# A change to a kernel

A Trainium2 kernel in raw Bass. Each change is traced through the code before it is run; then its result is given, and at the end why.

## The inputs

From the reference program:

~~~python
D_MODEL = 1024
BATCH = 1
SEQ = 256
DEPTH = 2
HEAD_DIM = 64
NSA_HEADS = 8
NSA_KV_HEADS = 2
NSA_GROUP = NSA_HEADS // NSA_KV_HEADS
MOBA_HEADS = 8
MIX_WIDTH = (NSA_HEADS + MOBA_HEADS) * HEAD_DIM
ROT_DIM = HEAD_DIM // 4
ROPE_THETA = 500000.0
CMP_LEN = 32
CMP_STRIDE = 16
CMP_HIDDEN = 256
SLC_BLOCK = 64
SLC_TOPN = 16
WINDOW = 512
MOBA_BLOCK = 256
MOBA_TOPK = 3
Q_BLOCK = 128
SLC_CHUNK = 128
MOBA_CHUNK = 32
D_FF = 2816
EPS = 1e-6
NEG = -1e30
FORCE_BONUS = 1e4
NSA_Q_COLS = NSA_HEADS * HEAD_DIM
NSA_KV_COLS = 3 * 2 * NSA_KV_HEADS * HEAD_DIM
NSA_GATE_COLS = NSA_HEADS * 3
MOBA_COLS = 3 * MOBA_HEADS * HEAD_DIM
IN_COLS = NSA_Q_COLS + NSA_KV_COLS + NSA_GATE_COLS + MOBA_COLS
A_HEADS = 8
IDX_HEADS = 4
IDX_DIM = 64
TOPK_MAX = 256
B_HEADS = 4
B_VDIM = 2 * HEAD_DIM
D_A = A_HEADS * HEAD_DIM
D_B = B_HEADS * B_VDIM
FFN_HIDDEN = -(-8 * D_MODEL // (3 * 256)) * 256
ROPE_THETA_2 = 10000.0
DENSE_Q_BLOCK = 128
SPARSE_Q_BLOCK = 32
POS_OFFSET_MAX = 4096
def setup_inputs(seed=0):
    out = dict(first_inputs(seed))
    for name, value in second_inputs(seed + 1).items():
        if name != "x":
            out[name + "_2"] = value
    return out
def setup_inputs(seed=0):
    import zlib
    import numpy as np
    out = dict(_drawn_inputs(seed))
    spreads = {}
    factors = {'pos_ck': 4.485,
     'norm_ffn2': 2.704,
     'a_q_norm_2': 8.0,
     'a_k_norm_2': 8.0,
     'idx_k_norm_2': 3.909,
     'b_q_norm_2': 6.398,
     'b_k_norm_2': 6.788,
     'b_subln_2': 3.718,
     'ffn_norm_2': 2.725}
    for name, (base, spread) in spreads.items():
        noise = np.random.default_rng([zlib.crc32(name.encode()), seed]).standard_normal(out[name].shape)
        drawn = base * np.exp(spread * noise) if base else spread * noise
        out[name] = __import__('jax').numpy.asarray(drawn.astype(out[name].dtype))
    for name, factor in factors.items():
        out[name] = (out[name] * factor).astype(out[name].dtype)
    return out
~~~

## The kernel

This version passes the check below. Parts that the changes do not touch are left out, as marked.

~~~python
import math
from contextlib import ExitStack
import concourse.bass as bass
from concourse import mybir
import numpy as np
ALU = mybir.AluOpType
ACT = mybir.ActivationFunctionType
AX = mybir.AxisListType
F32 = mybir.dt.float32
F32R = mybir.dt.float32r
I32 = mybir.dt.int32
P = 128
SEQ = 256
TT_ = SEQ // P
DM = 1024
KC = DM // P
DFF = 2816
FT = DFF // 256
DH = 64
DEPTH = 2
# ... lines 21 to 32 left out
U_UP, U_DOWN, U_OUT = 2 * FT, FT, 4
# ... lines 34 to 39 left out
P2_WIN = 0
# ... lines 41 to 44 left out
GAIN_FFN1, GAIN_MIX, GAIN_FFN2, GAIN_ATTN, GAIN_FFN, GAIN_FINAL = (2 * KC * k for k in range(6))
PAIRS1, PAIRS2 = 12, 8
TJ1, TJ2 = 11, 10
STAGES1, STAGES2 = 12, 14
# ... lines 49 to 67 left out
def build(nc, I, out):
    L = DEPTH
    with ExitStack() as ctx:
# ... lines 71 to 78 left out
        xn = sb("xn", [P, 2, DM])
        aT_hi = sb("aT_hi", [P, KC, SEQ], F32R)
        aT_lo = sb("aT_lo", [P, KC, SEQ], F32R)
# ... lines 82 to 112 left out
        ss = sb("ss", [P, 4])
# ... lines 114 to 140 left out
        row_gain = rg[:, :, :, :, :].rearrange("p a b c d -> p (a b c d)")[:, 0:DM]
# ... lines 142 to 152 left out
        pair_pT = (att[:, 1536:2304].rearrange("p (e n) -> p e n", e=2), xn[:, :, 0:384])
# ... lines 154 to 164 left out
        final_gain_loaded = sem("final_gain_loaded")
# ... lines 166 to 173 left out
        final_scaled = sem("final_scaled")
# ... lines 175 to 281 left out
        PARTS = ((0, 0), (0, 1), (1, 0), (1, 1))
        BANK1 = ((0, 1), (2, 3), (0, 1), (2, 3), (0, 1), (0, 1))
        STAGE_BANKS = (4, 5, 6, 7)
# ... lines 285 to 291 left out
        relu = xn[:, :, 0:384]
# ... lines 293 to 300 left out
        def _(sp):
            def load(st, p, pieces, it=0):
                sp.wait_ge(units_split, st.freed(p, it))
                assert len(pieces) == 2
                for dst, src in pieces:
                    sp.dma_start(dst, src).then_inc(loaded[st.slot(p)], 16)
# ... lines 307 to 312 left out
            def ffn_loads(st, l, p0, wg, up_off, wu, wd):
# ... lines 314 to 321 left out
                for t in range(3):
                    tile(t, p0 + 2 * t)
                with sp.Fori(0, 4) as it:
                    tile(it * 2 + 3, p0 + 6, it)
                    tile(it * 2 + 4, p0 + 8, it)
                for u in range(U_DOWN):
                    wide(st, l, p0 + U_UP + u, wd, 256 * u)
            def wide(st, l, p, w, r0):
                load(st, p, [(slot2(st, p)[:, c:c + 1, :], rows_of(w, l, r0 + P * c, 1, 0, DM)) for c in range(2)])
            def win_loads(st, l, p0, w, tiles):
                for n, (c0, m) in enumerate(tiles):
                    for j in range(2):
                        p = p0 + 2 * n + j
# ... lines 335 to 342 left out
            for name in ("norm_ffn1", "norm_mix", "norm_ffn2", "attn_norm_2", "ffn_norm_2"):
                sp.dma_start(gain_rows[at:at + L * KC, :], I[name].rearrange("l (c p) -> (l c) p", p=P))\
                    .then_inc(setup_loaded, 16)
                at += L * KC
            sp.dma_start(gain_rows[at:at + KC, :], I["norm_final"].rearrange("(c p) -> c p", p=P))\
# ... lines 348 to 350 left out
            for l in range(L):
# ... lines 352 to 379 left out
            sp.dma_start(row_gain, I["norm_final"].rearrange("(a n) -> a n", a=1).broadcast_to([P, DM]))\
                .then_inc(final_gain_loaded, 16)
            for l in range(L):
                st = stream2(l)
                sp.wait_ge(c_evac, 2 * L + 1)
                sp.wait_ge(par_free, l + 1)
                at = 0
                for name, m in (("a_q_norm_2", 64), ("a_k_norm_2", 64), ("idx_k_norm_2", 64), ("b_q_norm_2", 64),
                                ("b_k_norm_2", 64), ("b_subln_2", 128), ("diff_lambda_2", 256), ("lam_init", 2)):
                    src = I[name][bass.ds(l, 1)]
                    if name == "diff_lambda_2":
                        src = src.rearrange("a b c -> a (b c)")
                    sp.dma_start(par2[:, at:at + m], src.broadcast_to([P, m])).then_inc(params2_loaded, 16)
                    at += m
                win_loads(st, l, P2_WIN, I["w_in_2"], WIN2[:2])
# ... lines 395 to 397 left out
                win_loads(st, l, P2_WIN + 4, I["w_in_2"], WIN2[2:])
# ... lines 399 to 405 left out
            for i in range(2):
                sp.wait_ge(x_ready, 2 * (7 + 2 * L) + i + 1)
# ... lines 408 to 410 left out
        def _(pool):
# ... lines 412 to 427 left out
            for l in range(L):
# ... lines 429 to 464 left out
            for l in range(L):
                def rotate2(c0, n, tabs, scale=None):
# ... lines 467 to 472 left out
                    if scale is not None:
                        pool.wait_ge(head_sq, scale[1])
# ... lines 475 to 480 left out
                    if scale is not None:
                        pool.wait_ge(head_scale, scale[1])
                        for i in range(2):
                            nc.gpsimd.tensor_tensor(a[:, i], a[:, i], lanes(scale[0][:, i, :], DH), ALU.mult)
                        nc.gpsimd.drain()
                pool.wait_ge(final_scaled, 2)
# ... lines 487 to 505 left out
                yb = xn[:, :, 512:1024].rearrange("p i (h d) -> p i h d", d=P)
                pool.wait_ge(diff_evac, l * 4 + 4)
                for i in range(2):
                    nc.gpsimd.tensor_tensor(proj2[:, i, 2884:3396], xn[:, i, 512:1024], xn[:, i, 512:1024], ALU.mult)
# ... lines 510 to 521 left out
        def _(act):
            def split(st, p, it=0, m=None, c=4):
                s = st.slot(p)
                act.wait_ge(loaded[s], st.loads(p, it))
                act.wait_ge(units_used, st.freed(p, it))
                src, dst = raw[:, s, :], w_hi[:, s, :]
                if m is not None:
                    src, dst = (a.rearrange("p (c n) -> p c n", c=c)[:, :, 0:m] for a in (src, dst))
                nc.scalar.activation(dst, src, ACT.Copy).then_inc(units_hi, 1)
            def square(X, i, dump=xn, col=0):
                act.wait_ge(x_ready, X * 2 + (i + 1))
                nc.scalar.activation(dump[:, i, :], x[:, i, :], ACT.Square, accum_out=ss[:, col + i:col + i + 1])
# ... lines 534 to 536 left out
            def root(N, m=2):
                act.wait_ge(mean_sq, N + 1)
                nc.scalar.activation(rstd[:, 0:m], ss[:, 0:m], ACT.Sqrt).then_inc(roots, 1)
                act.wait_ge(rstd_ready, N + 1)
            def turned_in(st, S, gain, X, p, banks=STAGE_BANKS):
                stage(S, gain, PARTS[:2], banks=banks)
                square(X, 0)
                split(st, p + 2)
                stage(S, gain, PARTS[2:], first=2, banks=banks)
                square(X, 1)
                squared()
                split(st, p + 3)
            def stage(S, gain=None, parts=PARTS, first=0, banks=STAGE_BANKS):
                for n, (i, g) in enumerate(parts, first):
                    act.wait_ge(stage_T, S + (n + 1))
                    bank = ps[:, banks[2 * i + g], :].rearrange("p (c t) -> p c t", c=4)
                    tok = slice(P * i, P * i + P)
                    if gain is None:
                        o = nc.scalar.activation(aT_hi[:, 4 * g:4 * g + 4, tok], bank, ACT.Copy)
                    else:
                        for c in range(4):
                            o = nc.scalar.activation(aT_hi[:, 4 * g + c, tok], bank[:, c], ACT.Copy,
                                                     scale=gain_cols[:, gain + 4 * g + c:gain + 4 * g + c + 1])
                    o.then_inc(stage_hi, 1)
            def ffn(st, F, N, p0, nxt):
                def tile(t, pt, it=0, first=False):
                    if first:
                        root(N)
                    else:
                        for j in range(2):
                            split(st, pt + 2 + j, it)
                    act.wait_ge(units_used, st.used(pt + 1, it))
                    b = pt // 2 - p0 // 2
                    for i in range(2):
                        o = nc.scalar.activation(sil[:, b % 2, i], ps[:, 2 * (b % 2) + i, 0:256], ACT.Silu,
                                                 scale=rstd[:, i:i + 1])
                    o.then_inc(silu_done, 1)
                    if not first:
                        keep(t - 1, b + 1)
                def keep(t, b):
                    act.wait_ge(g_T, F * FT + t + 1)
                    nc.scalar.activation(gT_hi[:, bass.ds(t * 2, 2), :],
                                         ps[:, 4 + b % 2, :].rearrange("p (c n) -> p c n", c=2), ACT.Copy)\
                        .then_inc(gT_hi_done, 1)
                for t in range(3):
                    tile(t, p0 + 2 * t, first=(t == 0))
                with act.Fori(0, 4) as it:
                    tile(it * 2 + 3, p0 + 6, it)
                    tile(it * 2 + 4, p0 + 8, it)
                keep(FT - 1, FT - 1)
                for u in range(U_DOWN - 2):
                    split(st, p0 + U_UP + 2 + u)
                for args in nxt:
                    split(*args)
            def tj(T, k, dst, bank, sign=1.0):
                act.wait_ge(tj_done, T + k + 1)
                nc.scalar.activation(dst, ps[:, bank, 0:dst.shape[1] * SEQ]
                                     .rearrange("p (c n) -> p c n", n=SEQ), ACT.Copy, scale=sign).then_inc(tj_act, 1)
# ... lines 595 to 598 left out
            for l in range(L):
                st = stream1(l)
                after = stream1(l + 1) if l + 1 < L else stream2(0)
# ... lines 602 to 605 left out
                turned_in(st, l * STAGES1, GAIN_FFN1 + l * KC, l * 3, P1_FFN1)
                ffn(st, l * 2, l * 3, P1_FFN1, [(st, P1_WIN), (st, P1_WIN + 1)])
                turned_in(st, l * STAGES1 + 4, GAIN_MIX + l * KC, l * 3 + 1, P1_WIN)
                T, J, O = l * TJ1, l * PAIRS1, l * 4
                def evac(n):
                    c0, m = WIN1[n]
                    act.wait_ge(tile_half, l * 6 + (n + 1))
                    dst, src = proj1[:, 0, c0:c0 + m], ps[:, BANK1[n][0], 0:m]
                    if n == 1:
                        dst, src = paired(dst), src.rearrange("p (g r d) -> p g r d", g=2, d=DH)
                    nc.scalar.activation(dst, src, ACT.Copy, scale=rstd[:, 0:1]).then_inc(proj_act, 1)
                def item(k):
                    tj(T, k, tt1[:, ITEM1[k]:ITEM1[k] + 2, :], TBANK1[k], -1.0 if k in NEGATED1 else 1.0)
                def exps(k):
                    for e in range(2):
                        act.wait_ge(pair_masked, (J + k) * 4 + (2 * e + 2))
                        for i, (c, n) in enumerate(((0, P), (P, 2 * P))):
                            nc.scalar.activation(pair_p[:, k % 2, e, c:c + n], pair_p[:, k % 2, e, c:c + n], ACT.Exp,
                                                 bias=pair_max[:, k % 2, e, i:i + 1], scale=-1.0,
                                                 accum_out=pair_sums[:, k % 2, e, i:i + 1])
# ... lines 626 to 684 left out
                nc.scalar.activation(flat_cex, flat_csc, ACT.Exp, scale=DH ** -0.5).then_inc(c_exp, 1)
# ... lines 686 to 708 left out
                probs_turned(11)
                moba_hi(1)
                split(st, P1_FFN2)
                split(st, P1_FFN2 + 1)
                turned_in(st, l * STAGES1 + 8, GAIN_FFN2 + l * KC, l * 3 + 2, P1_FFN2, banks=STAGE_BANKS_FFN2)
                m = None if l + 1 < L else WIN2[0][1]
                ffn(st, l * 2 + 1, l * 3 + 2, P1_FFN2, [(after, 0, 0, m), (after, 1, 0, m)])
            for l in range(L):
                st = stream2(l)
                B = l * STAGES2 + STAGES1 * L
# ... lines 719 to 737 stand in the diff
                else:
                    turned_in(st, B, GAIN_ATTN + l * KC, l * 2 + 7, P2_WIN)
                    root(N)
                def win_split(n, j):
                    split(st, P2_WIN + 2 * n + j, 0, WIN2[n][1])
                def evac(n):
                    c0, m = WIN2[n]
                    act.wait_ge(tile_half, l * 11 + (12 + n + 1))
                    nc.scalar.activation(proj2[:, 0, c0:c0 + m], ps[:, BANK2[n][0], 0:m], ACT.Copy,
                                         scale=rstd[:, 0:1]).then_inc(proj_act, 1)
                    act.wait_ge(units_used, st.used(P2_WIN + 2 * n + 1))
                    nc.scalar.activation(proj2[:, 1, c0:c0 + m], ps[:, BANK2[n][1], 0:m], ACT.Copy,
                                         scale=rstd[:, 1:2]).then_inc(tile_done, 1)
                def head_squares(q):
                    n, c0, m0, _ = HEAD_NORMS[q]
                    nc.scalar.drain()
                    if q != 0:
                        nc.scalar.activation(squares2.rearrange("p (i n) -> p i n", i=2),
                                             proj2[:, :, c0:c0 + 512], ACT.Square).then_inc(head_sq, 1)
                    else:
                        for i in range(2):
                            nc.scalar.activation(squares2[:, 64 * i:64 * i + 64], proj2[:, i, c0:c0 + DH], ACT.Square,
                                                 accum_out=ms[:, m0 + i:m0 + i + 1])
# ... lines 761 to 769 left out
                def index_relu(h):
# ... lines 771 to 773 left out
                    nc.scalar.activation(relu[:, h % 2, :], ps[:, 4 + h % 2, 0:384], ACT.Relu, scale=DH ** -0.5)\
                        .then_inc(idx_relu, 1)
                def exps(k):
                    for e in range(2):
                        act.wait_ge(pair_masked, (J + k) * 4 + (2 * e + 2))
                        for i, (c, n) in enumerate(((0, P), (P, 2 * P))):
                            nc.scalar.activation(pair_p[:, k % 2, e, c:c + n], pair_p[:, k % 2, e, c:c + n], ACT.Exp,
                                                 bias=pair_max[:, k % 2, e, i:i + 1], scale=-1.0,
                                                 accum_out=pair_sums[:, k % 2, e, i:i + 1])
# ... lines 783 to 789 left out
                def diff_out(k):
                    act.wait_ge(pair_out, J + (k + 1))
                    nc.scalar.activation(xn[:, :, 512 + P * k:512 + P * k + P],
# ... lines 793 to 840 left out
                split(st, P2_WIN + 14)
# ... lines 842 to 846 left out
                split(st, P2_WIN + 15)
# ... lines 848 to 851 left out
                split(st, P2_WIN + 16)
# ... lines 853 to 855 left out
                split(st, P2_WIN + 17)
                exps(4)
                split(st, P2_WIN + 18)
                exps(5)
                split(st, P2_WIN + 19)
# ... lines 861 to 863 left out
                split(st, P2_WIN + 20)
                exps(7)
                sparse_hi(0)
                split(st, P2_WIN + 21)
# ... lines 868 to 877 left out
                stage(B + 4, parts=((0, 1), (1, 1)), banks=STAGE_BANKS_YB)
# ... lines 879 to 882 left out
                stage(B + 6, parts=((0, 0), (1, 0)), banks=STAGE_BANKS_UP)
                split(st, P2_OUT + 1)
                split(st, P2_OUT + 2)
                stage(B + 6, parts=((0, 1), (1, 1)), first=2, banks=STAGE_BANKS_UP)
# ... lines 887 to 889 left out
                turned_in(st, B + 10, GAIN_FFN + l * KC, l * 2 + 8, P2_FFN)
                after, m = stream2(l + 1), WIN2[0][1]
                ffn(st, l + 4, l * 2 + 7, P2_FFN, [(after, 0, 0, m), (after, 1, 0, m)] if l + 1 < L else [])
        @block.vector
        def _(dve):
            V = nc.vector
            def split(st, p, it=0, m=None, c=4):
                s = st.slot(p)
                dve.wait_ge(units_hi, st.index(p, it) + 1)
                a, h, o = raw[:, s, :], w_hi[:, s, :].bitcast(F32), w_lo[:, s, :]
                if m is not None:
                    a, h, o = (v.rearrange("p (c n) -> p c n", c=c)[:, :, 0:m] for v in (a, h, o))
                V.tensor_tensor(o, a, h, ALU.subtract).then_inc(units_split, 1)
            def norm(N):
                dve.wait_ge(squares, N + 1)
                V.tensor_scalar(ss[:, 0:2], ss[:, 0:2], 1.0 / DM, EPS, ALU.mult, ALU.add).then_inc(mean_sq, 1)
                dve.wait_ge(roots, N + 1)
                V.reciprocal(rstd[:, 0:2], rstd[:, 0:2]).then_inc(rstd_ready, 1)
                V.drain()
            def two_norms(N):
                dve.wait_ge(squares, N + 1)
                V.tensor_scalar(ss[:, 2:4], ss[:, 2:4], 1.0 / DM, EPS, ALU.mult, ALU.add)
                V.tensor_scalar(ss[:, 0:2], ss[:, 0:2], 1.0 / DM, None, ALU.mult)
                V.drain()
                V.scalar_tensor_tensor(ss[:, 0:2], ss[:, 2:4], EPS, ss[:, 0:2], ALU.mult, ALU.add).then_inc(mean_sq, 1)
                dve.wait_ge(roots, N + 1)
                V.reciprocal(rstd[:, 0:4], rstd[:, 0:4]).then_inc(rstd_ready, 1)
                V.drain()
            def stage(S, gain=None, parts=PARTS, first=0, banks=STAGE_BANKS):
                for n, (i, g) in enumerate(parts, first):
                    dve.wait_ge(stage_hi, S + (n + 1))
                    bank = ps[:, banks[2 * i + g], :].rearrange("p (c t) -> p c t", c=4)
                    tok = slice(P * i, P * i + P)
                    hi = aT_hi[:, 4 * g:4 * g + 4, tok].bitcast(F32)
                    if gain is None:
                        o = V.tensor_tensor(aT_lo[:, 4 * g:4 * g + 4, tok], bank, hi, ALU.subtract)
                    else:
                        for c in range(4):
                            o = V.scalar_tensor_tensor(aT_lo[:, 4 * g + c, tok], bank[:, c],
# ... lines 929 to 935 stand in the diff
                    else:
                        dve.wait_ge(units_used, st.used(p_last))
                    for n in range(2):
# ... lines 939 to 951 stand in the diff
                    else:
                        for j in range(2):
                            split(st, pt + 2 + j, it)
                    b = pt // 2 - p0 // 2
                    dve.wait_ge(silu_done, F * FT + t + 1)
                    for i in range(2):
                        o = V.scalar_tensor_tensor(gg[:, b % 2, i], ps[:, 2 * (b % 2) + i, 256:512],
                                                   rstd[:, i:i + 1], sil[:, b % 2, i], ALU.mult, ALU.mult)
                    o.then_inc(g_ready, 1)
                    if not first:
                        keep(t - 1, b + 1)
                def keep(t, b):
                    dve.wait_ge(gT_hi_done, F * FT + t + 1)
                    V.tensor_tensor(gT_lo[:, bass.ds(t * 2, 2), :],
                                    ps[:, 4 + b % 2, :].rearrange("p (c n) -> p c n", c=2),
                                    gT_hi[:, bass.ds(t * 2, 2), :].bitcast(F32), ALU.subtract).then_inc(gT_ready, 1)
                for t in range(3):
                    tile(t, p0 + 2 * t, first=(t == 0))
                with dve.Fori(0, 4) as it:
                    tile(it * 2 + 3, p0 + 6, it)
                    tile(it * 2 + 4, p0 + 8, it)
                keep(FT - 1, FT - 1)
                for u in range(U_DOWN - 2):
# ... lines 975 to 981 stand in the diff
                                sign, None, ALU.mult).then_inc(tj_dve, 1)
            dve.sem_inc(units_split, SLOTS)
            dve.sem_inc(par_free, 1)
            dve.sem_inc(c_evac, 1)
            C1 = 6.28125
            C2 = float(np.float32(np.round((2 * math.pi - C1) * 2.0 ** 19) / 2.0 ** 19))
            C3 = float(np.float32(2 * math.pi - C1 - C2))
            MAGIC = 12582912.0
            dve.wait_ge(rope_loaded, 32)
# ... lines 991 to 1019 left out
            V.tensor_tensor(gain_cols[:, GAIN_ATTN:GAIN_ATTN + KC], gain_cols[:, GAIN_ATTN:GAIN_ATTN + KC],
                            gain_cols[:, GAIN_FINAL:GAIN_FINAL + KC], ALU.mult).then_inc(gains_ready, 1)
            V.drain()
            dve.sem_inc(x_ready, 2)
            for l in range(L):
                st = stream1(l)
                after = stream1(l + 1) if l + 1 < L else stream2(0)
                if l == 0:
                    split(st, 0)
                    split(st, 1)
                    stage(0, GAIN_FFN1, PARTS[:2])
                turned_in(st, l * STAGES1, GAIN_FFN1 + l * KC, P1_FFN1)
                ffn(st, l * 2, l * 3, l * 3, P1_FFN1, [(st, P1_WIN), (st, P1_WIN + 1)],
                    S=l * STAGES1 + 4, gain=GAIN_MIX + l * KC)
                turned_in(st, l * STAGES1 + 4, GAIN_MIX + l * KC, P1_WIN)
                for t in (kflat_hi, kflat_lo, vflat_hi, vflat_lo):
                    V.memset(t[:, 480:578].bitcast(F32), 0.0)
                T, J, O = l * TJ1, l * PAIRS1, l * 4
                def evac(n):
                    c0, m = WIN1[n]
                    dve.wait_ge(units_used, st.used(win1_unit(n) + 1))
                    dst, src = proj1[:, 1, c0:c0 + m], ps[:, BANK1[n][1], 0:m]
                    if n == 1:
                        dst, src = paired(dst), src.rearrange("p (g r d) -> p g r d", g=2, d=DH)
                    V.tensor_scalar(dst, src, rstd[:, 1:2], None, ALU.mult).then_inc(proj_dve, 1)
                def item(k):
                    tj(T, k, tt1[:, ITEM1[k]:ITEM1[k] + 2, :], TBANK1[k], -1.0 if k in NEGATED1 else 1.0)
                def flatten(k):
                    dve.wait_ge(tj_done, T + k + 1)
                    src = ps[:, TBANK1[k], :].rearrange("p (g t) -> p g t", g=2)
                    for g in range(2):
                        for j in range(2):
                            q = slice(DH * j, DH * j + DH)
                            for half in range(2):
                                tok = src[q, g, 16 * half:16 * half + 240].rearrange("p (n c) -> p c n", c=16)
# ... lines 1055 to 1059 left out
                def masked(k):
# ... lines 1061 to 1064 left out
                    for e in range(2):
                        for i, (c, n) in enumerate(((0, P), (P, 2 * P))):
                            V.tensor_tensor_reduce(out=pair_p[:, k % 2, e, c:c + n], in0=ps[:, 4 + e, c:c + n],
                                                   in1=causal[:, c:c + n], scale=DH ** -0.5, scalar=3.0e38,
                                                   op0=ALU.add, op1=ALU.min, accum_out=pair_max[:, k % 2, e, i:i + 1])\
# ... lines 1070 to 1097 left out
                norm(l * 3 + 1)
# ... lines 1099 to 1212 left out
                probs_turned(10)
                probs(11)
                moba_lo(0)
                probs_turned(11)
                split(st, P1_OUT + 3)
                moba_lo(1)
                split(st, P1_FFN2)
                split(st, P1_FFN2 + 1)
                residual(st, l * 3 + 1, P1_OUT + U_OUT - 1, 1.0, S=l * STAGES1 + 8, gain=GAIN_FFN2 + l * KC,
                         src=OUT_BANKS1, banks=STAGE_BANKS_FFN2)
# ... lines 1223 to 1239 stand in the diff
                                ALU.mult)
                V.drain()
                V.tensor_reduce(lam[:, 0:2], score[:, 0:128].rearrange("p (a d) -> p a d", a=2), AX.X, ALU.add)\
                    .then_inc(lam_sums, 1)
                V.tensor_scalar(par2[:, 320:448], par2[:, 320:448], par2[:, 705:706], None, ALU.mult)
                W, T = l * 11, l * TJ2 + TJ1 * L
                J, O, A = l * PAIRS2 + PAIRS1 * L, l * 2 + 4 * L, l * 4 + (PAIRS1 * L - 4)
                def win_split(n, j):
                    split(st, P2_WIN + 2 * n + j, 0, WIN2[n][1])
                def gate(n, i):
# ... lines 1250 to 1252 left out
                    else:
                        dve.wait_ge(units_used, st.used(P2_WIN + 2 * n + 1))
# ... lines 1255 to 1289 left out
                def masked(k):
# ... lines 1291 to 1294 left out
                    for e in range(2):
                        for i, (c, n) in enumerate(((0, P), (P, 2 * P))):
                            V.tensor_tensor_reduce(out=pair_p[:, k % 2, e, c:c + n], in0=ps[:, 4 + e, c:c + n],
                                                   in1=(causal if k < 4 else score)[:, c:c + n], scale=DH ** -0.5,
                                                   scalar=3.0e38, op0=ALU.add, op1=ALU.min,
                                                   accum_out=pair_max[:, k % 2, e, i:i + 1]).then_inc(pair_masked, 1)
                def probs(k):
# ... lines 1302 to 1304 left out
                    for i, (c, n) in enumerate(((0, P), (P, 2 * P))):
                        p0, p1 = (pair_p[:, k % 2, e, c:c + n] for e in range(2))
# ... lines 1307 to 1309 left out
                        else:
                            V.tensor_scalar(p1, p1, f1, None, ALU.mult)
                            o = V.tensor_scalar(p0, p0, f0, None, ALU.mult)
                    if k < 4:
                        V.drain()
                        for i, (c, n) in enumerate(((0, P), (P, 2 * P))):
                            p0, p1 = (pair_p[:, k % 2, e, c:c + n] for e in range(2))
                            o = V.scalar_tensor_tensor(p0, p0, pair_factor[:, k % 2, 0, i:i + 1], p1, ALU.mult, ALU.add)
# ... lines 1318 to 1335 left out
                        gated(n, i, 0)
                def up_b(n):
                    dve.wait_ge(gates2_ready, l * 2 + 2)
                    for i in range(2):
                        if i == 0:
                            dve.wait_ge(up_half_done, l * 2 + (n + 1))
                        else:
                            dve.wait_ge(units_used, st.used(P2_UP + 2 * n + 1))
                        gb = gated(n, i, 1)
                        V.drain()
# ... lines 1346 to 1355 stand in the diff
                V.tensor_scalar(iw[:, 0, :], proj2[:, 0, 1856:1860], 0.5, None, ALU.mult)
                V.tensor_scalar(iw[:, 1, :], proj2[:, 1, 1856:1860], 0.5, None, ALU.mult)
                head_scales(0)
                win_split(2, 1)
                dve.wait_ge(lam_exp, l + 1)
                V.tensor_tensor(lam[:, 2:3], lam[:, 1:2], lam[:, 0:1], ALU.subtract)
                V.drain()
                V.tensor_tensor(lam[:, 2:3], lam[:, 2:3], par2[:, 704:705], ALU.subtract)
                win_split(3, 0)
                head_sums(1)
# ... lines 1366 to 1393 left out
                split(st, P2_WIN + 14)
# ... lines 1395 to 1398 left out
                split(st, P2_WIN + 15)
# ... lines 1400 to 1403 left out
                split(st, P2_WIN + 16)
# ... lines 1405 to 1411 left out
                dve.wait_ge(rot_ready, l * 5 + (4 * L + 5))
                gate(7, 0)
                split(st, P2_WIN + 17)
# ... lines 1415 to 1417 left out
                split(st, P2_WIN + 18)
# ... lines 1419 to 1422 left out
                split(st, P2_WIN + 19)
# ... lines 1424 to 1432 left out
                split(st, P2_WIN + 20)
# ... lines 1434 to 1440 left out
                split(st, P2_WIN + 21)
# ... lines 1442 to 1447 left out
                stage(B + 4, parts=((0, 1), (1, 1)), banks=STAGE_BANKS_YB)
# ... lines 1449 to 1453 left out
                stage(B + 6, parts=((0, 0), (1, 0)), banks=STAGE_BANKS_UP)
# ... lines 1455 to 1458 left out
                stage(B + 6, parts=((0, 1), (1, 1)), first=2, banks=STAGE_BANKS_UP)
# ... lines 1460 to 1464 left out
                residual(st, l * 2 + 6, P2_OUT + U_OUT - 1, 1.0, S=B + 10, gain=GAIN_FFN + l * KC)
                turned_in(st, B + 10, GAIN_FFN + l * KC, P2_FFN)
                last = l + 1 == L
                after, m = stream2(l + 1), WIN2[0][1]
                ffn(st, l + 4, l * 2 + 7, l * 2 + 7, P2_FFN, [] if last else [(after, 0, 0, m), (after, 1, 0, m)],
                    scale=1.0, S=None if last else B + STAGES2, gain=None if last else GAIN_ATTN + (l + 1) * KC)
        @block.tensor
        def _(pe):
# ... lines 1473 to 1479 left out
            def turned(src, i, g, banks=STAGE_BANKS):
                for c in range(4):
                    o = nc.tensor.transpose(ps[:, banks[2 * i + g], P * c:P * c + P],
                                            src[:, i, P * (4 * g + c):P * (4 * g + c) + P], ident[:, :])
                o.then_inc(stage_T, 1)
            def stage(src, ready, n, i, banks=STAGE_BANKS):
                pe.wait_ge(ready, n * 2 + (i + 1))
                turned(src, i, 0, banks)
                turned(src, i, 1, banks)
            def second_half(src, ready, n, banks=STAGE_BANKS):
                return lambda j, k: stage(src, ready, n, 1, banks) if (j, k) == (0, 2) else None
            def full_k(st, S, pt, it, banks, m, beside=None, before=None, half=None):
                for j, i in ((0, 0), (0, 1), (1, 0), (1, 1)) if S is None else ((0, 0), (1, 0), (0, 1), (1, 1)):
# ... lines 1493 to 1497 left out
                    if S is not None:
                        pe.wait_ge(stage_ready, S + (1 + 2 * i + j))
                    for c in range(4):
                        k = 4 * j + c
                        o = three(ps[:, banks[i], 0:m], aT_hi[:, k, P * i:P * i + P], aT_lo[:, k, P * i:P * i + P],
                                  w_hi[:, st.slot(p), 512 * c:512 * c + m], w_lo[:, st.slot(p), 512 * c:512 * c + m],
                                  k == 0, k == KC - 1)
# ... lines 1505 to 1544 left out
            def ffn(st, F, S, p0, X, nxt=None, banks=STAGE_BANKS):
                def tile(t, pt, it=0, stat=None):
                    b = pt // 2 - p0 // 2
                    if stat is None or stat >= 2:
                        pe.wait_ge(g_ready, F * FT + t - 1)
                    full_k(st, S if stat == 0 else None, pt, it, (2 * (b % 2), 2 * (b % 2) + 1), 512,
                           second_half(x, x_ready, X, banks) if stat == 0 else None)
                def turn(t, b, stat=None):
                    pe.wait_ge(g_ready, F * FT + t + 1)
                    if stat is None or stat >= 2:
                        pe.wait_ge(gT_ready, F * FT + t - 1)
                    for c in range(2):
                        for i in range(2):
                            o = nc.tensor.transpose(ps[:, 4 + b % 2, SEQ * c + P * i:SEQ * c + P * i + P],
                                                    gg[:, b % 2, i, P * c:P * c + P], ident[:, :])
                    o.then_inc(g_T, 1)
                def both(t, pt, it=0, stat=None):
                    tile(t, pt, it, stat)
                    b = pt // 2 - p0 // 2
                    if stat is None or stat >= 1:
                        turn(t - 1, b + 1, None if stat is None else stat - 1)
                for t in range(3):
                    both(t, p0 + 2 * t, 0, t)
                with pe.Fori(0, 4) as it:
                    both(it * 2 + 3, p0 + 6, it)
                    both(it * 2 + 4, p0 + 8, it)
                for u in range(U_DOWN - 2):
                    pe.wait_ge(gT_ready, F * FT + u + 1)
                    wide(st, p0 + U_UP + u, u, gT_hi, gT_lo, 2 * u, order=(1, 0) if u == 0 else (0, 1),
                         between=(lambda: turn(FT - 1, FT - 1)) if u == 0 else None)
                wide_pair(st, p0 + U_UP + U_DOWN - 2, gT_hi, gT_lo, 2 * (U_DOWN - 2),
                          lambda i, d: pe.wait_ge(gT_ready, F * FT + (U_DOWN - 1 + d)) if i == 0 else None,
                          (lambda: stage(x, x_ready, nxt, 0)) if nxt is not None else None)
            def tjobs(T, ks, jobs, src, tbank=lambda k: 4 + k % 4):
                for k in ks:
                    for e, c0 in enumerate(jobs[k]):
                        for i in range(2):
# ... lines 1582 to 1585 left out
                            else:
                                block_in = src[:, i, c0:c0 + P]
# ... lines 1588 to 1594 left out
            for l in range(L):
                st = stream1(l)
                if l == 0:
                    stage(x, x_ready, 0, 0)
                ffn(st, l * 2, l * STAGES1, P1_FFN1, l * 3, l * 3 + 1)
                T, J, O, W = l * TJ1, l * PAIRS1, l * 4, l * 6
# ... lines 1601 to 1625 left out
                def pair_pv(k):
# ... lines 1627 to 1629 left out
                    first = k in (0, 4, 8, 10)
                    for t, (c, n) in enumerate(((0, 2 * P), (2 * P, P))):
                        for e in range(2):
                            o = M(ps[DH * e:DH * e + DH, bank, c0 + 2 * P - n:c0 + 2 * P],
                                  proj1[:, t, v0[e]:v0[e] + DH], pair_pT[k % 2][:, e, c:c + n],
                                  start=first and t == 0, stop=t == 1 and k >= 8, skip_group_check=True)
                    o.then_inc(pair_out, 1)
                def tile(n, beside=None, before=None):
                    full_k(st, l * STAGES1 + 4 if n == 0 else None, win1_unit(n), 0, BANK1[n], WIN1[n][1], beside, before,
                           half=tile_half)
                def beside_kv(j, k):
                    if (j, k) == (0, 2):
                        stage(x, x_ready, l * 3 + 1, 1)
# ... lines 1643 to 1780 left out
                def out_product(u, i, c):
                    p, k = P1_OUT + u, 4 * (u // 2) + c
                    return three(ps[:, OUT_BANKS1[i][u % 2], :], aT_hi[:, k, P * i:P * i + P], aT_lo[:, k, P * i:P * i + P],
                                 w_hi[:, st.slot(p), 512 * c:512 * c + 512], w_lo[:, st.slot(p), 512 * c:512 * c + 512],
                                 k == 0, k == KC - 1)
# ... lines 1786 to 1797 left out
                def out_last():
                    for u, i, b in ((2, 0, 0), (2, 1, 0), (3, 0, 0), (2, 0, 1), (3, 0, 1), (3, 1, 0), (2, 1, 1), (3, 1, 1)):
# ... lines 1800 to 1802 left out
                        for c in (2 * b, 2 * b + 1):
                            if (u, i, c) == (2, 1, 3):
                                stage(x, x_ready, l * 3 + 2, 0, STAGE_BANKS_FFN2)
# ... lines 1806 to 1838 left out
                ffn(st, l * 2 + 1, l * STAGES1 + 8, P1_FFN2, l * 3 + 2, l * 3 + 3, banks=STAGE_BANKS_FFN2)
            for l in range(L):
                st = stream2(l)
                T, W, A, D = l * TJ2 + TJ1 * L, l * 11, l * 5 + 10, l * 5 + 12
                B, J, O = l * STAGES2 + STAGES1 * L, l * PAIRS2 + PAIRS1 * L, l * 2 + 4 * L
                def rotated(q):
                    pe.wait_ge(rot_ready, l * 5 + (4 * L + q + 1))
# ... lines 1846 to 1882 left out
                def pair_turn(k):
# ... lines 1884 to 1886 left out
                    if k > 4:
                        pe.wait_ge(pair_T_dve, l * 4 + (PAIRS1 * L + k - 4))
# ... lines 1889 to 1902 left out
                def sparse_pv(k):
                    pe.wait_ge(pair_T_act, J + (k + 1))
                    pe.wait_ge(pair_T_dve, l * 4 + (PAIRS1 * L + k - 3))
# ... lines 1906 to 1994 left out
                first = second_half(x, x_ready, 6 if l == 0 else l * 2 + 7)
                by_tile = {2: beside_idx, 3: beside_aq, 4: beside_bv, 5: beside_ak, 6: beside_av,
                           7: beside_g0, 8: beside_g1, 9: beside_g2, 10: beside_g3}
                for n in range(11):
                    f = by_tile.get(n)
                    full_k(st, B if n == 0 else None, P2_WIN + 2 * n, 0, BANK2[n], WIN2[n][1],
                           first if n == 0 else (lambda j, k: f(8 * j + k)) if f else None, free_banks(n), half=tile_half)
# ... lines 2002 to 2019 left out
                def diff_ready(i, c):
                    if c == 0:
                        pe.wait_ge(stage_ready, B + (5 + i))
                def beside_a0(at):
                    if at == 2:
                        pe.wait_ge(yb_ready, l + 1)
                        pe.wait_ge(pair_T_act, J + 8)
                        pe.wait_ge(pair_T_dve, l * 4 + (PAIRS1 * L + 4))
                        for i in range(2):
                            turned(xn, i, 1, STAGE_BANKS_YB)
# ... lines 2030 to 2041 left out
                def second():
                    pe.wait_ge(xn_ready, l * 4 + 3)
                    turned(xn, 0, 1, STAGE_BANKS_UP)
                    pe.wait_ge(stage_ready, B + 8)
# ... lines 2046 to 2048 left out
                pe.wait_ge(stage_ready, B + 7)
# ... lines 2050 to 2052 left out
                wide_pair(st, P2_OUT + U_OUT - 2, aT_hi, aT_lo, 2 * (U_OUT - 2),
                          lambda i, d: pe.wait_ge(stage_ready, B + (9 + i)),
# ... lines 2055 to 2084 left out
~~~

## The check

Each version is built for the chip and then run in the instruction-level simulator with its race detector on. The run must end, and the outputs must be finite and agree with the reference within bounds. A version can fail by a data race, a semaphore race, a deadlock, NaN or inf, wrong values, a read of memory that it has not written, or a refusal by the build. The simulator fills memory that was never written with NaN and refuses most reads of bytes that still belong to an earlier tile.

## Change 1, to the kernel above

~~~diff
--- before.py
+++ after.py
@@ -719,19 +719,21 @@
                 N, W, T = l * 2 + 6, l * 11, l * TJ2 + TJ1 * L
                 J, O = l * PAIRS2 + PAIRS1 * L, l * 2 + 4 * L
                 if l == 0:
+                    def square_scaled(i):
+                        act.wait_ge(final_scaled, i + 1)
+                        nc.scalar.drain()
+                        nc.scalar.activation(junk[:, i, :], xn[:, i, :], ACT.Square, accum_out=ss[:, i:i + 1])
                     junk = att[:, 0:2 * DM].rearrange("p (i n) -> p i n", i=2)
                     stage(B, GAIN_ATTN, PARTS[:2])
                     square(6, 0, junk, 2)
+                    square_scaled(0)
+                    stage(B, GAIN_ATTN, PARTS[2:], first=2)
                     split(st, 2)
-                    stage(B, GAIN_ATTN, PARTS[2:], first=2)
                     square(6, 1, junk, 2)
-                    split(st, 3)
-                    nc.scalar.drain()
-                    for i in range(2):
-                        act.wait_ge(final_scaled, i + 1)
-                        nc.scalar.activation(junk[:, i, :], xn[:, i, :], ACT.Square, accum_out=ss[:, i:i + 1])
+                    square_scaled(1)
                     squared()
                     root(N, 4)
+                    split(st, 3)
                     for i in range(2):
                         nc.scalar.activation(x[:, i, :], xn[:, i, :], ACT.Copy, scale=rstd[:, 2 + i:3 + i])\
                             .then_inc(x_ready, 1)
@@ -929,7 +931,8 @@
                                                        gain_cols[:, gain + 4 * g + c:gain + 4 * g + c + 1], hi[:, c],
                                                        ALU.mult, ALU.subtract)
                     o.then_inc(stage_ready, 1)
-            def residual(st, R, p_last, scale, S=None, gain=None, src=((0, 1), (2, 3)), banks=STAGE_BANKS):
+            def residual(st, R, p_last, scale, S=None, gain=None, src=((0, 1), (2, 3)), banks=STAGE_BANKS,
+                         final=False):
                 for i in range(2):
                     if i == 0:
                         dve.wait_ge(down_done, R + 1)
@@ -939,13 +942,17 @@
                         xs = x[:, i, 512 * n:512 * n + 512]
                         o = V.scalar_tensor_tensor(xs, ps[:, src[i][n], :], scale, xs, ALU.mult, ALU.add)
                     o.then_inc(x_ready, 1)
+                    if final:
+                        V.drain()
+                        dve.wait_ge(final_gain_loaded, 16)
+                        V.tensor_tensor(xn[:, i, :], x[:, i, :], row_gain, ALU.mult).then_inc(final_scaled, 1)
                     if i == 0 and S is not None:
                         stage(S, gain, PARTS[:2], banks=banks)
             def turned_in(st, S, gain, p, banks=STAGE_BANKS):
                 split(st, p + 2)
                 stage(S, gain, PARTS[2:], first=2, banks=banks)
                 split(st, p + 3)
-            def ffn(st, F, R, N, p0, nxt, scale=0.5, S=None, gain=None):
+            def ffn(st, F, R, N, p0, nxt, scale=0.5, S=None, gain=None, final=False):
                 def tile(t, pt, it=0, first=False):
                     if first:
                         norm(N)
@@ -975,7 +982,7 @@
                     split(st, p0 + U_UP + 2 + u)
                 for args in nxt:
                     split(*args)
-                residual(st, R, p0 + U_UP + U_DOWN - 1, scale, S, gain)
+                residual(st, R, p0 + U_UP + U_DOWN - 1, scale, S, gain, final=final)
             def tj(T, k, dst, bank, sign=1.0):
                 dve.wait_ge(tj_done, T + k + 1)
                 V.tensor_scalar(dst, ps[:, bank, 0:dst.shape[1] * SEQ].rearrange("p (c n) -> p c n", n=SEQ),
@@ -1223,17 +1230,20 @@
                 turned_in(st, l * STAGES1 + 8, GAIN_FFN2 + l * KC, P1_FFN2, banks=STAGE_BANKS_FFN2)
                 m = None if l + 1 < L else WIN2[0][1]
                 ffn(st, l * 2 + 1, l * 3 + 2, l * 3 + 2, P1_FFN2, [(after, 0, 0, m), (after, 1, 0, m)],
-                    S=(l + 1) * STAGES1, gain=GAIN_FFN1 + (l + 1) * KC if l + 1 < L else GAIN_ATTN)
+                    S=(l + 1) * STAGES1, gain=GAIN_FFN1 + (l + 1) * KC if l + 1 < L else GAIN_ATTN,
+                    final=l + 1 == L)
             for l in range(L):
                 st = stream2(l)
                 B = l * STAGES2 + STAGES1 * L
                 N = l * 2 + 6
                 if l == 0:
-                    dve.wait_ge(final_gain_loaded, 16)
-                    V.drain()
-                    for i in range(2):
-                        V.tensor_tensor(xn[:, i, :], x[:, i, :], row_gain, ALU.mult).then_inc(final_scaled, 1)
-                turned_in(st, B, GAIN_ATTN + l * KC, P2_WIN)
+                    stage(B, GAIN_ATTN, PARTS[2:], first=2)
+                    split(st, 2)
+                    two_norms(N)
+                    split(st, 3)
+                else:
+                    turned_in(st, B, GAIN_ATTN + l * KC, P2_WIN)
+                    norm(N)
                 dve.wait_ge(params2_loaded, (l + 1) * 128)
                 dl = par2[:, 448:704].rearrange("p (a b d) -> p a b d", a=2, b=2)
                 V.tensor_tensor(score[:, 0:128].rearrange("p (a d) -> p a d", a=2), dl[:, :, 0, :], dl[:, :, 1, :],
@@ -1346,10 +1356,6 @@
                         V.tensor_tensor(xn[:, i, 512 * n:512 * n + 512],
                                         proj2[:, i, GATES2 + 512 * n:GATES2 + 512 * n + 512], gb, ALU.add)\
                             .then_inc(xn_ready, 1)
-                if l == 0:
-                    two_norms(N)
-                else:
-                    norm(N)
                 win_split(2, 0)
                 head_sums(0)
                 dve.wait_ge(tile_done, W + 1)
~~~

### Trace

1. Hunks in order.
- ACT, stream 2, `l == 0`: `square_scaled(i)` is introduced and interleaved with `stage` and `square`; `split(st, 3)` moves after `root(N, 4)`. Touches `junk` (in `att`), `ss`, `xn`, `x`, `final_scaled`, `units_hi`.
- DVE `residual`: with `final`, it drains, waits `final_gain_loaded`, writes `xn[:, i, :]` and increments `final_scaled`.
- DVE `ffn` takes and passes on `final`.
- DVE stream 1: `final` is true for FFN2 of the last layer.
- DVE stream 2: the old `xn` products go; `l == 0` runs stage, split 2, `two_norms`, split 3; `l == 1` runs `turned_in`, then `norm`.
- The later norm calls before `win_split(2, 0)` are removed.

2. Numbers for stream 2, `l == 0`, L = 2: B = 24, N = 6. `square(6, i)` waits `x_ready` 13 and 14. The stream-1 norms carry N 0 to 5, so `squares` and `mean_sq` reach 7 at N = 6. The first-half stage counts are 25 and 26, the second-half counts 27 and 28.

3. Can DVE hang on `final_gain_loaded` in `residual`, now earlier? SP issues the `row_gain` DMA before the stream-2 loop. Before this residual, DVE has run `for args in nxt: split(*args)` for stream-2 units 0 and 1. Those splits wait `units_hi`, which ACT raises only after `loaded`, and SP issues these loads after the `row_gain` DMA in program order. The DMA has therefore been issued, whatever the unseen wait before it is. Its full 16 will arrive, and the Trainium skill's DMA page says that only the full 16 means the data has landed.

4. DVE trip i = 0: it updates `x[:, 0]`, raises `x_ready` to 13, drains, writes `xn[:, 0]` and raises `final_scaled` to 1, then runs stage 25, 26. ACT runs stage 25, 26 first, needing `stage_T` from PE. PE needs only `x_ready` 13, raised before the product. ACT then squares x into `ss[2]` and waits `final_scaled` 1, which DVE raised before entering its stage wait. No cycle here.

5. DVE trip i = 1: it waits `units_used` at `st.used(p_last)`, updates `x[:, 1]`, raises `x_ready` to 14, writes `xn[:, 1]` and raises `final_scaled` to 2. PE's `second_half` waits `x_ready` 14 at (0, 2) of tile 0 and transposes the second token half. Tile 0 begins with units 0 and 1 and stage counts 25 and 26, all available. ACT's stage 27, 28 follows, and DVE's stage 27, 28 follows ACT.

6. Splits and norms in the two queues. ACT: stage, split 2, square(6, 1), `square_scaled(1)`, `squared`, root, split 3. DVE: stage, split 2, `two_norms`, split 3. DVE split 2 waits `units_hi` for unit 2, given before ACT's later squares. `two_norms` waits `squares` 7, ACT waits `mean_sq` 7, DVE waits `roots` 7, ACT waits `rstd_ready` 7. Only afterwards does either touch unit 3. PE tile 1 needs unit 3, but nothing in the norm exchange needs PE tile 1. ACT's split 2 also waits for its slot to be freed: the slot's earlier user lies before this point, since units 0 and 1 were already placed and PE reaches the older units without the new norm. The unit order 2, 3 in `units_hi` and `units_split` is unchanged.

7. Does the early `xn[:, 0]` write collide with a user of `xn` during FFN2? In ordinary layers `square(X, 0)` dumps into `xn[:, 0]` after the first `x_ready`, while PE can still be in the down projection for i = 1, so this half has no down-projection operand. The FFN2 squares of X = 5 wrote `xn`, but `norm(5)` waited for `squares` before the tiles. Mixing's `pair_pT` in `xn` was consumed before the output projection fed the mixing residual. `xn[:, 1]` is written after the last down unit is used. X = 6 dumps into `junk`, not `xn`. Closed.

8. Same-engine hazards. DVE writes x and the product reads it: `V.drain()` stands between. ACT writes `junk[:, 0]` twice and `junk[:, 1]` twice: `square_scaled` drains before each second write. `junk[:, 0]` was already written at this stage by `square(6, 0, junk, 2)`, so no new area is touched early. Accumulators are distinct: `ss[2]`, `ss[0]`, `ss[3]`, `ss[1]`. ACT writes `ss[0]` after `final_scaled` 1, past DVE's `norm(5)` on the DVE queue, and root 5 preceded on ACT.

9. The ACT copy into `x[:, i]` after root: PE's transposes of x have finished (ACT waited `stage_T` 28), and DVE's product reads are finished (`final_scaled` 2). `xn` is read after those same increments. `rstd[:, 2:4]` is ready by `rstd_ready`. `row_gain` is last read by the products before `final_scaled` 2, so Pool's `wait_ge(final_scaled, 2)` still protects whatever follows it.

10. PSUM: `residual` reads banks 0, 1, then 2, 3. Stage count 25 comes after the first pair is read, and PE's second token half waits stage counts 27 and 28, after the second pair. The new product touches SBUF only, so it adds no bank access. Its operands, two SBUF tensors starting at partition 0, are legal for VectorE.

11. `l == 1`: DVE `turned_in` ends with split 3, then `norm(8)` waits `squares` 9. ACT `turned_in` calls `squared()` before its split 3 and then `root(8)`. They match. The lambda block now follows the norm; does ACT need `lam_sums` before root? The printed ACT block goes from `turned_in` straight to root. SP's parameter load waits `par_free` and precedes the window loads, so postponing the DVE wait on it cannot block it.

12. The removed late norm took a drain with it, between the `par2[:, 320:448]` scaling and `head_sums(0)`. The printed neighbours read `proj2`, `lam` and `par2[:, 704:705]`, not the scaled columns. `lam[:, 0:2]` is consumed after `lam_exp`. The body of `head_sums` and the reader of the scaled columns are left out. The `lam` subtraction keeps its own drain. The values of both norms do not depend on the move, because `ss` is complete at `squares`.

13. Weighing: the riskiest new access is DVE's write of `xn[:, 0]` inside the last FFN2 residual. It is closed by earlier `xn` users being retired and by `square_scaled` waiting `final_scaled, i + 1`. The wait chains form no cycle, and the same arithmetic is kept. The residual doubt lies in the left-out lines and the removed drain. The forecast is a pass.

Verdict before the run: it passes the check (chance of passing: 86 in 100).

### Result

The version passed the check. It also gave the right result on a Trainium2 chip.

## Why change 1 passed

A near version deadlocked:

~~~text
DeadlockException: Deadlock detected!
simulate(): machine quiescent with 45 timeline(s) still parked — deadlock:
  core 0 I-10541: parked on SemWait { wait: SyncWait { sync_type: semaphore, id: 105, ant_name: Some("units_split"), wait_mode: sem_ge_imm, wait_value: Some(180), wait_reg: None }, receive_overhead_ns: 29 }
  core 0 I-
~~~

From that version to this one:

~~~diff
--- before.py
+++ after.py
@@ -1240,7 +1240,9 @@
                     stage(B, GAIN_ATTN, PARTS[2:], first=2)
                     split(st, 2)
+                    two_norms(N)
                     split(st, 3)
                 else:
                     turned_in(st, B, GAIN_ATTN + l * KC, P2_WIN)
+                    norm(N)
                 dve.wait_ge(params2_loaded, (l + 1) * 128)
                 dl = par2[:, 448:704].rearrange("p (a b d) -> p a b d", a=2, b=2)
@@ -1355,8 +1357,4 @@
                                         proj2[:, i, GATES2 + 512 * n:GATES2 + 512 * n + 512], gb, ALU.add)\
                             .then_inc(xn_ready, 1)
-                if l == 0:
-                    two_norms(N)
-                else:
-                    norm(N)
                 win_split(2, 0)
                 head_sums(0)
~~~

The riskiest place is the ACT reorder: for `l == 0`, `root(N, 4)` now precedes `split(st, 3)`. With N = 6, `root` waits for `mean_sq` 7 and `rstd_ready` 7, and both come only from DVE's `two_norms(N)`. DVE's own `split(st, 3)` waits `units_hi` for unit 3, which ACT raises only in its later `split(st, 3)`. The code decides the case: since ACT reaches the norm exchange before unit 3, DVE's in-order queue must reach it before unit 3 too. The line that ensures it is `two_norms(N)` between DVE's `split(st, 2)` and `split(st, 3)`.

The near version kept `two_norms(N)` down before `win_split(2, 0)`. DVE stopped in `split(st, 3)` waiting for ACT, and ACT stopped in `root` waiting for DVE. Unit 3's `units_split` increment never came. The message shows a wait on `units_split` at 180, likely a consumer or loader behind that split; it does not name the ACT and DVE pair.

In the kernel before the change the late norm was harmless, because ACT ran `split(st, 3)` before its two squares of `xn` and `root(N, 4)`. For `l == 1`, ACT's `turned_in` still splits unit 3 before `root(N)`, so the moved `norm(N)` is not what prevents the cycle there.

The trace in hindsight. The forecast was right. Step 6 decided it: it matched `squares`, `mean_sq`, `roots` and `rstd_ready` at 7 and found that "Only afterwards does either touch unit 3." Steps 3 to 5 correctly clear the earlier `xn` product of a wait cycle. Step 6's slot reuse, step 7's claim that `pair_pT` was consumed, and step 12's removed drain rest partly on left-out lines. The pass and the correct chip result show no failure from them in those runs, but the simulator pass alone settles nothing about the chip. Step 13 named the write of `xn[:, 0]` as the riskiest access, while the near version shows the norm order was the tighter spot.

To carry over. When a change moves one engine's split behind a two-way norm exchange, check that the partner engine also reaches its half of the exchange before it waits for that split.
